# A change to a kernel

A Trainium2 kernel in Tile. Each change is traced through the code before it is run; then its result is given, and at the end why.

## The inputs

From the reference program:

~~~python
D_MODEL = 1024
BATCH = 1
SEQ = 1024
DEPTH = 1
DEC_BATCH = 8
DEC_SEQ = 8
PAST_LEN = 8192
PAGE_SIZE = 128
PLE_DIM = 256
D_FF = 2816
NORM_EPS = 1e-6
GDN_HEADS = 4
GDN_DK = 128
GDN_DV = 128
GDN_CONV = 4
GDN_CHUNK = 64
SWA_HEADS = 8
SWA_KV_HEADS = 2
SWA_HD = 64
WINDOW = 128
ROT_DIM = SWA_HD // 4
ROPE_THETA = 500000.0
GDN_QK_W = GDN_HEADS * GDN_DK
GDN_V_W = GDN_HEADS * GDN_DV
GDN_CONV_W = 2 * GDN_QK_W + GDN_V_W
SWA_Q_W = SWA_HEADS * SWA_HD
SWA_KV_W = SWA_KV_HEADS * SWA_HD
MIX_W = GDN_V_W + SWA_Q_W
IN_SIZES = (GDN_CONV_W, GDN_V_W, GDN_HEADS, GDN_HEADS, SWA_Q_W, SWA_KV_W, SWA_KV_W)
IN_W = sum(IN_SIZES)
kernel_name = 'hymba_gdn_swa_macaron_decode_step'
_first_inputs = setup_inputs
_narrow_inputs = setup_inputs
~~~

The reference program's inputs, by name, type and shape:

~~~text
x_prompt: float32 [1, 1024, 1024]
x_sample: float32 [8, 8, 1024]
state_gdn: float32 [1, 8, 4, 128, 128]
state_conv: float32 [1, 8, 3, 1536]
cache_swa_k: float32 [1, 8, 128, 2, 64]
cache_swa_v: float32 [1, 8, 128, 2, 64]
p_prompt: float32 [1, 1, 1024, 256]
p_sample: float32 [1, 8, 8, 256]
norm_ffn1: float32 [1, 1024]
ffn1_gu: float32 [1, 1024, 5632]
ffn1_down: float32 [1, 2816, 1024]
norm_mix: float32 [1, 1024]
w_in: float32 [1, 1024, 2824]
conv_w: float32 [1, 4, 1536]
a_log: float32 [1, 4]
dt_bias: float32 [1, 4]
gdn_norm: float32 [1, 128]
sinks: float32 [1, 8]
w_out: float32 [1, 1024, 1024]
norm_ffn2: float32 [1, 1024]
ffn2_gu: float32 [1, 1024, 5632]
ffn2_down: float32 [1, 2816, 1024]
norm_ple: float32 [1, 1024]
ple_proj: float32 [1, 256, 1024]
ple_gate: float32 [1, 1024, 1024]
norm_final: float32 [1024]
~~~

## The kernel

This version passes the check below. Parts that the changes do not touch are left out, as marked.

~~~python
from contextlib import ExitStack
import numpy as np
import concourse.bass as bass
import concourse.tile as tile
from concourse import mybir
from concourse._compat import with_exitstack
F32 = mybir.dt.float32
F32R = mybir.dt.float32r
I32 = mybir.dt.int32
AF = mybir.ActivationFunctionType
ALU = mybir.AluOpType
AX = mybir.AxisListType
PSUM = bass.MemoryType.PSUM
DRAM = bass.MemoryType.DRAM
P = 128
D = 1024
KD = D // P
SEQ = 1024
DB = 8
DT = 8
NS = DB * DT
NT = SEQ + NS
DFF = 2816
NF = DFF // P
NCH = 9
WIN = 128
PLE = 256
EPS = 1e-6
QW = NT // 4
HW = NT // 2
CH = [(i * QW, QW) for i in range(4)]
# ... lines 32 to 34 left out
BL = 32
G_F1, G_MIX, G_F2, G_PLE, G_FIN, G_GDN, G_CONV = 0, 8, 16, 24, 32, 40, 41
# ... lines 37 to 40 left out
CHAIN = ("so", "lv", "lvs", "pre", "go", "out", "qs")
OPT = dict(m=2, a=1, c=1, g=2, t=2, pkk0=1, pkk1=2, pdc0=0, pdc1=0, plv00=0, plv01=1, plv10=0, plv11=2, plv20=0, plv21=1, plv30=0,
# ... lines 43 to 45 left out
def _tables():
# ... lines 47 to 60 left out
    for half in range(2):
        new = np.where((kb == half * 4 + rb) & (kt <= rt), 0.0, NEG)
        items.append((f"dec{half}", np.concatenate([old, new], axis=1)))
    cols, off, at = [], {}, 0
# ... lines 65 to 80 left out
    return np.eye(P, dtype=np.float32), np.concatenate(cols, axis=1), off, rope, lower
def _lay_in(i):
    def columns(m):
        return m.reshape(NT, -1, P).transpose(2, 1, 0)
    def units(w):
# ... lines 86 to 91 left out
    wo = i["w_out"][0]
    wo = np.concatenate([wo[:512], wo[512:].reshape(2, 4, 64, D).transpose(1, 0, 2, 3).reshape(512, D)])
# ... lines 94 to 97 left out
    out = dict(
        x=columns(np.concatenate([i["x_prompt"][0], i["x_sample"].reshape(NS, D)])),
        p=columns(np.concatenate([i["p_prompt"][0, 0], i["p_sample"][0].reshape(NS, PLE)])),
        gu1=units(i["ffn1_gu"][0]), gu2=units(i["ffn2_gu"][0]),
        dn1=i["ffn1_down"][0].reshape(NF, P, D), dn2=i["ffn2_down"][0].reshape(NF, P, D),
# ... lines 103 to 128 left out
def decoder_layer(ctx: ExitStack, tc: tile.TileContext, mix_off, a, o):
    nc = tc.nc
    V, S, T, G = nc.vector, nc.scalar, nc.tensor, nc.gpsimd
    dr = ctx.enter_context(tc.tile_pool(name="dr", bufs=1, space=DRAM))
    def pool(st, name, bufs, side="left", space=None):
        kw = dict(space=space) if space is not None else dict(side=side)
        return st.enter_context(tc.tile_pool(name=name, bufs=bufs, reuse_waits="tile", **kw))
    cst = pool(ctx, "cst", 1)
    wr = pool(ctx, "wr", 4)
    wh = pool(ctx, "wh", 2)
    hs = pool(ctx, "hs", 3)
    xs = pool(ctx, "xs", 1)
    ident = cst.tile([P, P], F32, name="ident")
    ones_r = cst.tile([P, P], F32R, name="ones")
    ones = ones_r.bitcast(F32)
    vecs = cst.tile([P, NVEC], F32, name="vecs")
    gates, filled, fill = [], [0], [False]
    def mm(out, lhsT, rhs, start=True, stop=True):
        i = T.matmul(out, lhsT=lhsT, rhs=rhs, start=start, stop=stop)
        if fill[0] and OPT["q"]:
            at = filled[0] // OPT["q"]
            if at < len(gates):
                tc.add_manual_dep(i.ins, gates[at], NOSYNC, reason="fills the time up to the next step of the state")
                filled[0] += 1
        return i
# ... lines 154 to 159 left out
        V.tensor_scalar(out=y.bitcast(I32), in0=v.bitcast(I32), scalar1=-0.5, scalar2=float(0x5F3759DF),
                        op0=ALU.mult, op1=ALU.add)
        for _ in range(3):
# ... lines 163 to 166 left out
    def split(hi, lo, src, eng=V):
        S.copy(hi, src)
        eng.tensor_tensor(out=lo, in0=src, in1=hi.bitcast(F32), op=ALU.subtract)
    def raw_unit(src, cols=1024):
        raw = wr.tile([P, 1024], F32, tag="raw", name="raw")[:, :cols]
        nc.sync.dma_start(out=raw, in_=src)
        return raw
    def unit(src, eng=V):
        raw = raw_unit(src)
        w = wh.tile([P, 2, 1024], F32R, tag="t", name="t")
        split(w[:, 0], w[:, 1], raw, eng)
        return w[:, 0], w[:, 1]
    def acc3(ps, parts):
        n = len(parts)
        for idx, (whi, wlo, xhi, xlo) in enumerate(parts):
            mm(ps, whi, xhi, start=idx == 0, stop=False)
            mm(ps, whi, xlo, start=False, stop=False)
            mm(ps, wlo, xhi, start=False, stop=idx == n - 1)
    def blocks(w, n=KD):
        return [(w[0][:, k * P : (k + 1) * P], w[1][:, k * P : (k + 1) * P]) for k in range(n)]
    nc.scalar.dma_start(out=vecs, in_=a["vecs"])
    nc.scalar.dma_start(out=ident, in_=a["ident"])
    V.tensor_scalar(out=ones_r, in0=ident, scalar1=0.0, scalar2=1.0, op0=ALU.mult, op1=ALU.add)
    def slot(p, tag, shape, dtype=F32, name="s"):
        return p.tile([P] + shape, dtype, tag=tag, name=name)
    class Norm:
        def __init__(self, h, gcol):
            self.rows, self.gcol = h, gcol
            self.parts, self.acc = {}, [xs.tile([P, HW], F32, tag=f"r{c}", name=f"r{c}") for c in range(2)]
        def row(self, c, k, tp):
            src = self.rows[:, k, c * HW : (c + 1) * HW]
            g = vecs[:, self.gcol + k : self.gcol + k + 1]
            x = self.parts[c, k] = slot(xs, f"{'ab'[c]}{k}", [2, HW], F32R, "xn")
            S.activation(out=x[:, 0], in_=src, func=AF.Copy, scale=g)
            V.scalar_tensor_tensor(out=x[:, 1], in0=src, scalar=g, in1=x[:, 0].bitcast(F32), op0=ALU.mult, op1=ALU.subtract)
            if k == 0:
                S.activation(out=self.acc[c], in_=src, func=AF.Square)
            else:
# ... lines 205 to 230 stand in the diff
                                    scalar1=1.0 / D, scalar2=EPS, op0=ALU.mult, op1=ALU.add)
            r = rsqrt(cst, v, [P, nt], "nr")
# ... lines 233 to 259 stand in the diff
        wp = pool(up, tag + "w", 1, "right")
        tp = pool(up, tag + "t", 2, "right")
        ps = pool(up, tag + "ps", 8, space=PSUM)
        X, H = {}, {}
        PLACES = ([(xs, f"a{k}") for k in range(8)] + [(ys, f"y{k}") for k in range(6)],
                  [(ys, f"y{k}") for k in range(6, 14)] + [(xs, f"b{k}") for k in range(6)])
        def operands(c):
            if c == 0:
                hq = [[slot(ys, f"y{6 + 2 * i + j}", [KH, QW], name="hq") for j in range(2)] for i in range(2)]
            else:
                hq = [wh.tile([P, KD, QW], F32, tag="t", name="hq") for _ in range(2)]
                hq = [[h[:, :KH], h[:, KH:]] for h in hq]
            H[c] = hq
            for i in range(2):
                t0 = (2 * c + i) * QW
                for j in range(2):
                    for k in range(0, KH, 2 if c == 0 and i == 0 and not before else KH):
                        n = 2 if c == 0 and i == 0 and not before else KH
                        nc.sync.dma_start(out=hq[i][j][:, k : k + n], in_=src[:, j * KH + k : j * KH + k + n, t0 : t0 + QW])
            yield
            acc = tp.tile([P, HW], F32, tag="acc", name="acc", bufs=1)
            for i, eng in enumerate((G, V)):
# ... lines 282 to 293 stand in the diff
            places = dict(zip([(o, q) for o in ("B11", "B21", "B22", "T1", "T2", "T4", "T3") for q in range(2)], PLACES[c]))
            x = X[c] = {}
            def parts(o, src, eng=V):
                x[o] = tuple(slot(*places[o, q], [KH, QW], F32R, "hl"[q] + o) for q in range(2))
                split(*x[o], src, eng)
            for i in range(2):
                for j in range(2):
# ... lines 301 to 306 stand in the diff
                        parts("B22", hq[i][j], G)
                    yield
            (b11, b21), (b12, b22) = hq
# ... lines 310 to 344 stand in the diff
                I[c]["act"] = hs.tile([P, HW], F32, tag="row", name="act")
                I[c]["o0"], I[c]["o1"] = I[c]["act"][:, :QW], I[c]["act"][:, QW:]
            def product(i, *then):
                for c in cs2:
                    pt_ = ps.tile([P, 512], F32, tag="m", name="p" + WOPS[i])[:, :QW]
                    (wh_, wl), (xh, xl) = w[WOPS[i]], X[c][OPS[i]]
                    acc3(pt_, [(wh_[:, j * P : (j + 1) * P], wl[:, j * P : (j + 1) * P], xh[:, j], xl[:, j]) for j in range(KH)])
                    for out, x in then:
                        if x is None:
# ... lines 354 to 359 stand in the diff
                S.activation(out=I[c]["s0"], in_=I[c]["s0"], func=AF.Silu)
            product(2, ("u2", "p1"))
            product(3, ("u3", "u2"))
            product(4, ("o0", "u3"))
            for c in cs2:
                G.tensor_tensor(out=I[c]["o0"], in0=I[c]["s0"], in1=I[c]["o0"], op=ALU.mult)
            product(5, ("u3", "u3"), ("u2", "u2"))
            product(6, ("s1", "u2"))
            for c in cs2:
# ... lines 369 to 387 stand in the diff
                    g, x = vecs[:, gcol + k : gcol + k + 1], H[0][i][k // KH][:, k % KH]
                    hi, lo = (plain[k][:, q, i * QW : (i + 1) * QW] for q in range(2))
                    S.activation(out=hi, in_=x, func=AF.Copy, scale=g)
                    V.scalar_tensor_tensor(out=lo, in0=x, scalar=g, in1=hi.bitcast(F32), op0=ALU.mult, op1=ALU.subtract)
            def plain_product(w, i, name):
                pp_ = ps.tile([P, 512], F32, tag="m", name=name)[:, :QW]
                s = slice(i * QW, (i + 1) * QW)
                acc3(pp_, [w[k] + (plain[k][:, 0, s], plain[k][:, 1, s]) for k in range(KD)])
                return pp_
            def finish(f, i, act, pg_, pu):
                r, tg, tu = H["r", 0][:, i * QW : (i + 1) * QW], temp("p1"), temp("u2")
                V.tensor_tensor(out=tg, in0=pg_, in1=r, op=ALU.mult)
                S.activation(out=tg, in_=tg, func=AF.Silu)
                V.tensor_tensor(out=tu, in0=pu, in1=r, op=ALU.mult)
                G.tensor_tensor(out=act[:, i * QW : (i + 1) * QW], in0=tu, in1=tg, op=ALU.mult)
# ... lines 403 to 413 stand in the diff
            next(steps)
# ... lines 415 to 472 stand in the diff
                            xh, xl = (x[:, j, i * QW : (i + 1) * QW] for j in range(2))
# ... lines 474 to 481 stand in the diff
                        V.scalar_tensor_tensor(out=hm, in0=pd[m][i], scalar=0.5, in1=hm, op0=ALU.mult, op1=ALU.add)
                    end(c, q * KH + m)
        return st, end
    w_in = a["w_in"]
    scrH, scrO = (dr.tile([P, KD, NT], F32, name=n) for n in ("scrH", "scrO"))
    scrT = dr.tile([8, P, NT], F32, name="scrT")
    scrK = dr.tile([NT, 2, 512], F32, name="scrK")
# ... lines 489 to 492 left out
    scrD = dr.tile([NCH, P, 4, P], F32, name="scrD")
    scrY = dr.tile([NCH, P, 4, P], F32, name="scrY")
    scrZ = dr.tile([4, P, NT], F32, name="scrZ")
    scrQ = dr.tile([4, P, SEQ], F32, name="scrQ")
    scrG = dr.tile([8, P, NT], F32, name="scrG")
    def after(gcol, store=None):
        def start(h1, ps, fp, ys):
            nm = Norm(h1, gcol)
            def row(c, k):
# ... lines 502 to 513 stand in the diff
    pps = pool(ppst, "pps", OPT["m"], space=PSUM)
    pa = pool(ppst, "ppa", OPT["a"], space=PSUM)
    pc_ = pool(ppst, "ppc", OPT["c"], space=PSUM)
    pg = pool(ppst, "ppg", OPT["g"], space=PSUM)
    pw = pt = pool(ppst, "ppt", OPT["t"], space=PSUM)
# ... lines 519 to 521 left out
    pp = pool(rtop, "pp", 2, "right")
    mp = pool(rtop, "mp", 1, "right")
    def B(i, shape, name, dtype=F32):
        return big.tile([P] + shape, dtype, tag=f"b{i}", name=name)
    ctile = mp.tile([P, a["mixc"].shape[1]], F32, name="ctile")
    nc.sync.dma_start(out=ctile, in_=a["mixc"])
    def C(name):
        at, n = mix_off[name]
        return ctile[:, at : at + n]
    lmask = mp.tile([P, P + NS], F32R, name="lmask")
    lraw = B(12, [P + NS], "lraw")
    nc.sync.dma_start(out=lraw, in_=a["lower"])
    G.tensor_copy(lmask, lraw)
    ksT = mp.tile([P, NT], F32, name="ksT")
    vtok = mp.tile([P, NCH, P], F32, name="vtok")
    cs = {n: mp.tile([P, NCH, 4], F32, name="cs" + n) for n in ("sA", "nk", "kd", "egcn", "egc", "egl", "eq", "g")}
    gp = mp.tile([P, 2, NCH, 4], F32R, name="gp")
    eglS = mp.tile([P, DB, 4], F32, name="eglS")
    cvt_ = B(13, [12, 51], "cvt")
    cvs, cvo = cvt_[:, :, :24], cvt_[:, :, 24:]
    qd = mp.tile([P, DB, 4, DT], F32, name="qd")
    ss = mp.tile([P, NCH, 8], F32, name="ss")
    ab = mp.tile([P, NCH, 8], F32, name="ab")
    nc.scalar.dma_start(out=cvs, in_=a["sconv"])
    V.memset(ss, 1.0)
    V.memset(ab, 0.0)
    def proj_ps(ci, early):
# ... lines 549 to 585 stand in the diff
        G.memset(pre[:, 0:3], 0.0)
        G.tensor_copy(pre_s[:, :, 0:3], cvs[:, m].rearrange("p (b j) -> p b j", j=3))
        def ev_pre(pm, c0, wd, r):
            n = min(wd, SEQ - c0)
            V.tensor_tensor(out=pre[:, 3 + c0 : 3 + c0 + n], in0=pm[:, :n], in1=r[:, :n], op=ALU.mult)
# ... lines 591 to 597 stand in the diff
            wj = vecs[:, G_CONV + 12 * j + m : G_CONV + 12 * j + m + 1]
            for dst, src in ((cv[:, :SEQ], pre[:, j : j + SEQ]), (cv_s, pre_s[:, :, j : j + DT])):
                if j == 0:
                    S.activation(out=dst, in_=src, func=AF.Copy, scale=wj)
                else:
                    V.scalar_tensor_tensor(out=dst, in0=src, scalar=wj, in1=dst, op0=ALU.mult, op1=ALU.add)
# ... lines 604 to 610 stand in the diff
        if m >= 4:
            tok = B((14, 15)[m % 2], [8, P], "tok")
            tokS = B(16, [P], "tokS")[:NS]
        for t0 in range(0, NCH, 4):
            nt = min(4, NCH - t0)
            n = P if t0 < 8 else NS
            ptk = pt.tile([P, 4, P], F32, tag="t", name="ptk")
            for q in range(nt):
                T.transpose(ptk[:n, q], cv[:, (t0 + q) * P : (t0 + q) * P + n], ident)
            if m < 8:
                for q in range(nt):
                    junk = pp.tile([P, P], F32, tag="junk", name="junk", bufs=1)
                    S.activation(out=junk[:n], in_=ptk[:n, q], func=AF.Square, accum_out=ss[:n, t0 + q, m : m + 1])
            if m >= 4:
                if t0 < 8:
                    S.copy(tok[:, t0 : t0 + 4], ptk)
# ... lines 627 to 633 left out
        V.tensor_tensor(out=out, in0=x, in1=y, op=op)
    def scalars():
        tmp = B(12, [14, NCH, 4], "ctmp")
        x, t, s, s2, q, beta, sk, sV = (tmp[:, i] for i in range(8))
        tt(x, ab[:, :, 0:4], bc(vecs[:, G_DT : G_DT + 4], 1, NCH), ALU.add)
        V.scalar_tensor_tensor(out=t, in0=x, scalar=-1.0, in1=x, op0=ALU.mult, op1=ALU.max)
        S.activation(out=t, in_=t, func=AF.Exp, scale=-1.0)
        V.tensor_scalar(out=s, in0=t, scalar1=2.0, scalar2=None, op0=ALU.add)
# ... lines 642 to 644 left out
        V.tensor_scalar(out=q, in0=s2, scalar1=1.0 / 19.0, scalar2=None, op0=ALU.mult)
        for d in (17, 15, 13, 11, 9, 7, 5, 3):
            V.scalar_tensor_tensor(out=q, in0=q, scalar=1.0 / d, in1=s2, op0=ALU.add, op1=ALU.mult)
        V.scalar_tensor_tensor(out=q, in0=q, scalar=1.0, in1=s, op0=ALU.add, op1=ALU.mult)
        V.tensor_scalar(out=x, in0=x, scalar1=0.0, scalar2=None, op0=ALU.max)
        V.scalar_tensor_tensor(out=x, in0=q, scalar=2.0, in1=x, op0=ALU.mult, op1=ALU.add)
# ... lines 651 to 653 left out
        V.scalar_tensor_tensor(out=g, in0=x, scalar=-1.0, in1=bc(ea, 1, NCH), op0=ALU.mult, op1=ALU.mult)
        split(gp[:, 0], gp[:, 1], g)
        S.activation(out=beta, in_=ab[:, :, 4:8], func=AF.Exp, scale=-1.0)
        V.tensor_scalar(out=beta, in0=beta, scalar1=1.0, scalar2=None, op0=ALU.add)
        V.reciprocal(beta, beta)
        V.tensor_scalar(out=sk, in0=ss[:, :, 4:8], scalar1=EPS, scalar2=None, op0=ALU.add)
# ... lines 660 to 677 left out
        for dst, at in ((cs["egc"], 0), (cs["kd"], 64)):
# ... lines 679 to 684 left out
        V.tensor_scalar(out=cs["egcn"], in0=cs["egc"], scalar1=-1.0, scalar2=None, op0=ALU.mult)
    def q_scalars():
        V.tensor_scalar(out=cs["eq"], in0=ss[:, :, 0:4], scalar1=EPS, scalar2=128.0 * EPS, op0=ALU.add, op1=ALU.mult)
    def ntok(c):
        return P if c < 8 else NS
    def gps(name, w=P, key=None):
        at = OPT[key or name]
        return (pg, pa, pc_, pt, pps)[at].tile([P, 4, P], F32, tag="gactm"[at], name=name)[:, :, :w]
    def stage1(c):
        n, t0 = ntok(c), c * P
# ... lines 695 to 705 left out
        V.tensor_tensor(out=dec, in0=dec, in1=bc(Uc, 1, 4), op=ALU.mult)
# ... lines 707 to 739 left out
        V.tensor_tensor(out=t.rearrange("p h (b r) -> p h b r", b=nb), in0=bc(xc, 2, nb),
                        in1=bc(bc(m, 1, 4), 3, n // nb), op=ALU.mult)
    def load_x(t, c):
        n, src, q0, bl = (P, scrX, 4 * c, BL) if c < 8 else (NS, scrXs, 0, DT)
# ... lines 744 to 747 left out
    def levels(cs2, b0):
# ... lines 749 to 767 left out
        for b in (32, 64):
# ... lines 769 to 786 left out
            else:
                for j in R2:
                    pE, _ = bank(j, b)
# ... lines 790 to 798 left out
    def prep(s, c):
        n, t0 = ntok(c), c * P
# ... lines 801 to 822 left out
        return dict(c=c, n=n, t0=t0, v=v_, q=qk[:, :4], k=qk[:, 4:], qW=qk, XT=XT, KQ=KQ, kd=kd, vw=vw, oo=X[:n, 0], ot=Y[:, 0, :, :n])
    St = [None]
    stt = []
    def chain(I):
# ... lines 827 to 830 left out
        S1 = stt[0][:, c % 2]
# ... lines 832 to 867 left out
    def outp(I, alone=False):
# ... lines 869 to 880 left out
        V.scalar_tensor_tensor(out=mo, in0=mo, scalar=1.0 / P, in1=cs["eq"][:n, c], op0=ALU.mult, op1=ALU.add)
        ro = rsqrt(pp, mo, [n, 4], "ro")
        V.tensor_tensor(out=oo, in0=oo, in1=bc(ro, 2, P), op=ALU.mult)
        px = gps("pxg", n)
# ... lines 885 to 889 left out
    def sample_a(I, hh, slot):
# ... lines 891 to 893 left out
        pb = gps("pb").rearrange("p h q -> p (h q)")[:, : 2 * NS].rearrange("p (b w t) -> p b w t", w=2, t=DT)
# ... lines 895 to 898 left out
        G.tensor_tensor(out=S0, in0=S0, in1=bc(eglS[:, :, hh], 2, P), op=ALU.mult)
# ... lines 900 to 908 left out
        V.tensor_tensor(out=vm, in0=bc(I["vw"][:, hh], 1, DB), in1=bc(C("bm8")[:NS], 2, P), op=ALU.mult)
# ... lines 910 to 920 left out
        rot = pp.tile([P, NT], F32, tag="cv", name="rot")
# ... lines 922 to 925 left out
        G.tensor_tensor(out=rot, in0=rot, in1=trig[1], op=ALU.mult)
        V.tensor_tensor(out=x, in0=x, in1=trig[0], op=ALU.mult)
        V.tensor_tensor(out=dst, in0=x, in1=rot, op=ALU.add)
    def swa_k(w):
        xk = pp.tile([P, NT], F32, tag="pre", name="xk")
# ... lines 931 to 933 left out
    def swa_v(w):
        xv = pp.tile([P, NT], F32, tag="pre", name="xv")
        proj(w, plain(xv))
        for t0 in range(0, NCH, 4):
            nt = min(4, NCH - t0)
# ... lines 939 to 947 left out
        xq = pp.tile([P, NT], F32, tag="pre", name="xq")
# ... lines 949 to 952 left out
    def small(name, shape):
        return pp.tile([P] + shape, F32, tag=name, name=name)
    def softmax_out(e, mx, den, skc):
        V.tensor_tensor(out=e, in0=skc, in1=mx, op=ALU.subtract)
        S.activation(out=e, in_=e, func=AF.Exp)
        V.tensor_tensor(out=e, in0=e, in1=den, op=ALU.add)
# ... lines 959 to 980 left out
        V.tensor_scalar(out=nmx, in0=mx, scalar1=-1.0, scalar2=None, op0=ALU.mult)
# ... lines 982 to 986 left out
    def swa_b(g, u, sk, sc, pT, lo, mx, den, e, late):
# ... lines 988 to 992 left out
        for q in range(2):
            k0 = lo[q] // P
            px = bank("px", [2, 2, P], "px")
# ... lines 996 to 1008 left out
        V.tensor_tensor(out=os.rearrange("p q (k d) -> p q k d", k=2), in0=po, in1=bc(rd, 3, 64), op=ALU.mult)
        px = bank("pxo", [2, P], "pxo")
# ... lines 1011 to 1015 left out
    def swa(g, u, slot):
        wait.append(swa_a(g, u, slot))
        if len(wait) > 1:
            swa_b(*wait.pop(0))
    def swa_end():
        while wait:
            swa_b(*wait.pop(0))
# ... lines 1023 to 1031 left out
    def swa_sample(half, slot):
# ... lines 1033 to 1047 left out
        V.tensor_scalar(out=nmx, in0=mx, scalar1=-1.0, scalar2=None, op0=ALU.mult)
# ... lines 1049 to 1051 left out
        px = pw.tile([P, 2, 2, P], F32, tag="t", name="pxd")
# ... lines 1053 to 1065 left out
        V.tensor_tensor(out=os, in0=po, in1=bc(rd, 2, 64), op=ALU.mult)
# ... lines 1067 to 1072 left out
    def z_tile(m, w):
        cv = pp.tile([P, NT], F32, tag="cv", name="cvz")
        proj(w, plain(cv))
        S.activation(out=cv, in_=cv, func=AF.Silu)
        nc.scalar.dma_start(out=scrZ[m], in_=cv)
    def mix_split(k, late):
        c0, c1 = (HW, NT) if late else (0, HW)
        gt = pp.tile([P, NT], F32, tag="pre", name="gt")[:, c0:c1]
        nc.sync.dma_start(out=gt, in_=scrG[k, :, c0:c1])
        if k < 4:
            zt = pp.tile([P, NT], F32, tag="cv", name="zt")[:, c0:c1]
            nc.sync.dma_start(out=zt, in_=scrZ[k, :, c0:c1])
            (G if OPT["zp"] else V).tensor_tensor(out=gt, in0=gt, in1=zt, op=ALU.mult)
        x = oh[late, k] = slot(xs, f"{'ab'[late]}{k}", [2, HW], F32R, "oh")
        split(x[:, 0], x[:, 1], gt)
    def out_half(m, w, late, ps):
        w = blocks(w)
        row = hs.tile([P, HW], F32, tag="row", name="row")
        c0 = HW * late
        nc.sync.dma_start(out=row, in_=scrH[:, m, c0 : c0 + HW])
        for i in range(2):
            po = ps.tile([P, 512], F32, tag="m", name="pf")[:, :QW]
            s = slice(i * QW, (i + 1) * QW)
            fill[0] = True
            acc3(po, [w[k] + tuple(oh[late, k][:, j, s] for j in range(2)) for k in range(KD)])
            fill[0] = False
# ... lines 1099 to 1105 stand in the diff
    def go(c):
        chain(I[c])
    def out(c):
        outp(I[c], c == 0)
    def pre(i, c):
        I[c] = prep(i, c)
# ... lines 1112 to 1118 stand in the diff
            swa_q(m - 16, w)
        elif m == 20:
            trig = load_rope()
            swa_k(w)
        else:
            swa_v(w)
# ... lines 1125 to 1134 left out
    ops = dict(co=lambda m: conv_out(m, cvt[m]), sc=scalars, qs=q_scalars, s1=stage1, so=solve,
               lv=lambda i, b: levels((2 * i, 2 * i + 1), b), lvs=levels_sample, pre=lambda c, b: pre(b, c), go=go, out=out,
               end=end_state, cvo=conv_state, swa=swa, swe=swa_end, swl=swa_load, sws=swa_sample, sa=sam_a, sb=sam_b,
               so8=sam_out, ml=mix_split)
    first_tile = next(x[1] for x in ORDER if x[0] == "T")
    todo = [x for x in ORDER if x[0] in ("T", "wo")]
    rows_done = [x[1] for x in todo if x[0] == "wo"]
    todo += [("wf", m) for m in rows_done[:-2]]
    tiles = [x[1] for x in todo if x[0] == "T"]
    def weight(x):
        with tc.high_priority(OPT["hw"]) if OPT["hw"] else ExitStack():
            return unit((w_in if x[0] == "T" else a["w_out"])[x[1]], eng=G if OPT["wp"] and x[0] == "T" else V)
    ws = [weight(x) for x in todo[:2]]
    todo = todo[2:]
# ... lines 1149 to 1161 stand in the diff
                kept.append((x[0], w))
            else:
                next_weight()
        else:
            ahead = OPT["hc"] if op in CHAIN else OPT["hs"]
            with tc.high_priority(ahead) if ahead else ExitStack():
                ops[op](*x)
    for m in rows_done[:-2]:
        kept.append((m, None))
    def late_row(m, w):
        def go(ps):
            out_half(m, w or ws.pop(0), 1, ps)
            next_weight()
        return go
# ... lines 1176 to 1182 stand in the diff
    for k in range(kp):
        raw = slot(ys, f"y{k}", [NT], name="praw")
        nc.sync.dma_start(out=raw, in_=a["p"][:, k])
        for c in range(2):
            x = px[c, k] = slot(ys, f"y{2 + 2 * k + c}", [2, HW], F32R, "px")
            split(x[:, 0], x[:, 1], raw[:, c * HW : (c + 1) * HW], G)
    qws = []
    for j, i in enumerate((0, 4)):
        raw = wr.tile([P, 4, PLE], F32, tag="raw", name="qraw")
        nc.sync.dma_start(out=raw, in_=a["proj"][i : i + 4].rearrange("m p c -> p m c"))
        qw = [slot(ys, f"y{6 + 2 * j + q}", [4, PLE], F32R, "qw") for q in range(2)]
        split(*qw, raw)
        qws += [[(qw[0][:, m, k * P : (k + 1) * P], qw[1][:, m, k * P : (k + 1) * P]) for k in range(kp)] for m in range(4)]
    fa = slot(ys, "y10", [NT], name="fa")
    def ple(m, qs):
        gw = blocks(unit(a["gate"][m]))
        def product(q):
            pp_ = ps.tile([P, 512], F32, tag="m", name="pg")[:, :QW]
            acc3(pp_, [gw[k] + nm.x(q, k) for k in range(KD)])
            return pp_
        def finish(q, pg):
            s, i = slice(q * QW, (q + 1) * QW), slice(q % 2 * QW, q % 2 * QW + QW)
            pq = ps.tile([P, 512], F32, tag="m", name="pq")[:, :QW]
            acc3(pq, [qws[m][k] + (px[q // 2, k][:, 0, i], px[q // 2, k][:, 1, i]) for k in range(kp)])
            tg = fp.tile([P, QW], F32, tag="tmp", name="tg")
            V.tensor_tensor(out=tg, in0=pg, in1=nm.r(q), op=ALU.mult)
            S.activation(out=tg, in_=tg, func=AF.Sigmoid)
            V.tensor_tensor(out=tg, in0=tg, in1=pq, op=ALU.mult)
            V.tensor_tensor(out=h1[:, m, s], in0=h1[:, m, s], in1=tg, op=ALU.add)
            sq = fa[:, s] if m == 0 else fp.tile([P, HW], F32, tag="sq", name="sq")[:, :QW]
            S.activation(out=sq, in_=h1[:, m, s], func=AF.Square)
            if m:
# ... lines 1215 to 1223 stand in the diff
        s = slice(q * QW, (q + 1) * QW)
        for k in ks:
            hk = h1[:, k, s]
            g = vecs[:, G_FIN + k : G_FIN + k + 1]
            if k in pool_rows:
                G.tensor_tensor(out=hk, in0=hk, in1=nm.r(q), op=ALU.mult)
                S.activation(out=hk, in_=hk, func=AF.Copy, scale=g)
            else:
                V.scalar_tensor_tensor(out=hk, in0=hk, scalar=g, in1=nm.r(q) if r is None else r, op0=ALU.mult, op1=ALU.mult)
# ... lines 1233 to 1253 stand in the diff
    import concourse.bacc as bacc
    from concourse.bass_utils import run_bass_kernel_spmd
    nc = bacc.Bacc("TRN2", target_bir_lowering=False, num_devices=1, dynamic_dma_scratch_size=1024)
    arrays = _lay_in(inputs)
    arrays["ident"], arrays["mixc"], mix_off, arrays["rope"], arrays["lower"] = _tables()
    aps = {n: nc.dram_tensor("in_" + n, x.shape, mybir.dt.from_np(x.dtype), kind="ExternalInput").ap() for n, x in arrays.items()}
# ... lines 1260 to 1264 left out
~~~

## The check

Each version is built for the chip and then run in the instruction-level simulator with its race detector on. The run must end, and the outputs must be finite and agree with the reference within bounds. A version can fail by a data race, a semaphore race, a deadlock, NaN or inf, wrong values, a read of memory that it has not written, or a refusal by the build. The simulator fills memory that was never written with NaN and refuses most reads of bytes that still belong to an earlier tile. Tile gives a tile its slot at its first write; tiles of one tag take their slots in the order in which the code first writes them, while other ready work may be reordered; a deadlock over slots is found when the kernel is built.

## Change 1, to the kernel above

~~~diff
--- before.py
+++ after.py
@@ -205,26 +205,28 @@
                 sq = tp.tile([P, HW], F32, tag="sq", name="sq")
                 S.activation(out=sq, in_=src, func=AF.Square)
                 G.tensor_tensor(out=self.acc[c], in0=self.acc[c], in1=sq, op=ALU.add)
-        def sums(self, c, ps, tp):
-            for i, r in enumerate(rms(ps, tp, self.acc[c])):
+        def roots(self, c, ps, tag, dgs):
+            self.spread = roots(ps, tag, dgs, self.acc[c])
+        def sums(self, c):
+            for i, r in enumerate(self.spread()):
                 S.copy(self.acc[c][:, i * QW : (i + 1) * QW], r)
         def x(self, q, k):
             s = slice(q % 2 * QW, q % 2 * QW + QW)
             return self.parts[q // 2, k][:, 0, s], self.parts[q // 2, k][:, 1, s]
         def r(self, q):
             return self.acc[q // 2][:, q % 2 * QW : q % 2 * QW + QW]
-    def rms(ps, tp, acc):
+    def roots(ps, tag, dgs, acc):
         w = acc.shape[-1]
         nt = (w + P - 1) // P
         full = w // P
+        pss = ps.tile([P, 512], F32, tag=tag, name="pss")
+        for t in range(nt):
+            n = min(P, w - t * P)
+            mm(pss[:n, 2 * t : 2 * t + 2], acc[:, t * P : t * P + n], ones[:, 0:2])
         with tc.high_priority():
-            pss = ps.tile([P, 512], F32, tag="m", name="pss")
             v = cst.tile([P, NTT], F32, tag="nv", name="nv", bufs=2)[:, :nt]
             if w % P:
                 V.memset(v, 1.0)
-            for t in range(nt):
-                n = min(P, w - t * P)
-                mm(pss[:n, 2 * t : 2 * t + 2], acc[:, t * P : t * P + n], ones[:, 0:2])
             for n, t0, t1 in ((P, 0, full), (w % P, full, nt)):
                 if t1 > t0:
                     V.tensor_scalar(out=v[:n, t0:t1], in0=pss[:n, : 2 * nt].rearrange("p (t two) -> p t two", two=2)[:, t0:t1, 0],
@@ -233,27 +235,29 @@
             parts = cst.tile([P, 2, NTT], F32R, tag="np", name="np", bufs=2)[:, :, :nt]
             V.tensor_copy(parts[:, 0], r)
             V.tensor_tensor(out=parts[:, 1], in0=r, in1=parts[:, 0].bitcast(F32), op=ALU.subtract)
-            dgs = []
             for q, eng in enumerate((V, G)):
-                dg = tp.tile([P, HW], F32R, tag=f"dg{q}", name="dg", bufs=1)[:, :w]
+                dg = dgs[q] = dgs[q][:, :w]
                 rq = parts[:, q].bitcast(F32)
                 eng.tensor_tensor(out=dg[:, : full * P].rearrange("p (t q) -> p t q", q=P), in0=bc(ident, 1, full),
                                   in1=bc(rq[:, :full], 2, P), op=ALU.mult)
                 if full < nt:
                     eng.tensor_tensor(out=dg[:, full * P :], in0=ident[:, : w % P],
                                       in1=rq[:, full:].to_broadcast([P, w % P]), op=ALU.mult)
-                dgs.append(dg)
+        def spread():
             pbs = []
             for i in range(w // QW):
-                pb = ps.tile([P, 512], F32, tag="m", name="pb")[:, :QW]
+                pb = ps.tile([P, 512], F32, tag=tag, name="pb")[:, :QW]
                 for q in range(2):
                     mm(pb, ones_r, dgs[q][:, i * QW : (i + 1) * QW], start=q == 0, stop=q == 1)
                 pbs.append(pb)
-        return pbs
+            return pbs
+        return spread
+    def diagonals(tp):
+        return [tp.tile([P, HW], F32R, tag=f"dg{q}", name="dg", bufs=1) for q in range(2)]
     scrU = dr.tile([NF, P, NT], F32, name="scrU")
     OPS = ("B11", "B21", "T2", "T3", "T4", "T1", "B22")
     WOPS = ("A11", "A12", "S2", "S3", "A22", "S1", "S4")
-    HEAD = 3
+    HEAD = 4
     def ffn(w_gu, w_dn, gcol, tag, src, alone, last, before=()):
         st, up = ExitStack(), ExitStack()
         ys = pool(st, tag + "y", 1, "right")
@@ -282,12 +286,16 @@
                 sq = [slot(*((ys, f"y{10 + j}") if c == 0 else (xs, f"b{6 + j}")), [KH, QW], name="sq") for j in range(2)]
                 for j in range(2):
                     S.activation(out=sq[j], in_=hq[i][j], func=AF.Square)
+                    if c:
+                        yield
                 eng.tensor_tensor(out=sq[0], in0=sq[0], in1=sq[1], op=ALU.add)
                 eng.tensor_tensor(out=sq[0][:, :2], in0=sq[0][:, :2], in1=sq[0][:, 2:], op=ALU.add)
                 eng.tensor_tensor(out=acc[:, i * QW : (i + 1) * QW], in0=sq[0][:, 0], in1=sq[0][:, 1], op=ALU.add)
             yield
+            spread = roots(ps, "m", diagonals(tp), acc)
+            yield
             r = tp.tile([P, HW], F32, tag="r", name="r", bufs=1)
-            for i, pb in enumerate(rms(ps, tp, acc)):
+            for i, pb in enumerate(spread()):
                 S.copy(r[:, i * QW : (i + 1) * QW], pb)
             H["r", c] = r
             yield
@@ -301,6 +309,9 @@
                     for k in range(KH):
                         V.scalar_tensor_tensor(out=hq[i][j][:, k], in0=hq[i][j][:, k], scalar=vecs[:, gcol + j * KH + k : gcol + j * KH + k + 1],
                                                in1=r[:, i * QW : (i + 1) * QW], op0=ALU.mult, op1=ALU.mult)
+                        if k == 1:
+                            yield
+                    yield
                     if i == 0:
                         parts(("B11", "B21")[j], hq[i][j])
                     elif j:
@@ -310,35 +321,40 @@
             def minus(out, p_, m_, eng=V):
                 eng.tensor_tensor(out=out, in0=p_, in1=m_, op=ALU.subtract)
             minus(b11, b12, b11)
+            yield
             parts("T1", b11)
             yield
             minus(b12, b22, b12, G)
+            yield
             parts("T3", b12, G)
             yield
             minus(b22, b22, b11)
+            yield
             parts("T2", b22)
             yield
             minus(b21, b21, b22)
+            yield
             parts("T4", b21)
         def weights(f):
             g, u = (raw_unit(w_gu[f + NF * i]) for i in range(2))
             (a11, a12), (a21, a22) = ((x[:, :512], x[:, 512:]) for x in (g, u))
+            s1 = wp.tile([P, 512], F32, tag="s1", name="s1")
             w = {o: tuple(wp.tile([P, 512], F32R, tag=q + o, name=q + o) for q in ("h", "l")) for o in WOPS}
+            G.tensor_tensor(out=s1, in0=a22, in1=a21, op=ALU.add)
+            G.tensor_tensor(out=a21, in0=a11, in1=a21, op=ALU.subtract)
             split(*w["A11"], a11)
             split(*w["A12"], a12)
-            split(*w["A22"], a22)
-            G.tensor_tensor(out=a22, in0=a22, in1=a21, op=ALU.add)
-            G.tensor_tensor(out=a21, in0=a11, in1=a21, op=ALU.subtract)
-            G.tensor_tensor(out=a11, in0=a22, in1=a11, op=ALU.subtract)
+            G.tensor_tensor(out=a11, in0=s1, in1=a11, op=ALU.subtract)
+            G.tensor_tensor(out=a12, in0=a12, in1=a11, op=ALU.subtract)
             split(*w["S2"], a11)
             split(*w["S3"], a21)
-            split(*w["S1"], a22)
-            G.tensor_tensor(out=a12, in0=a12, in1=a11, op=ALU.subtract)
+            split(*w["A22"], a22)
+            split(*w["S1"], s1)
             split(*w["S4"], a12)
             return w
         def temp(n):
             return tp.tile([P, QW], F32, tag=n, name=n)
-        def hidden(f, w, cs2):
+        def hidden(f, w, cs2, tick=None):
             I = {}
             for c in cs2:
                 I[c] = {n: temp(n) for n in ("p1", "u2", "u3", "s0", "s1")}
@@ -354,6 +370,8 @@
                             S.copy(I[c][out], pt_)
                         else:
                             V.tensor_tensor(out=I[c][out], in0=I[c][x], in1=pt_, op=ALU.add)
+                if tick is not None:
+                    tick()
             product(0, ("p1", None))
             product(1, ("s0", "p1"))
             for c in cs2:
@@ -369,19 +387,31 @@
                 S.activation(out=I[c]["s1"], in_=I[c]["s1"], func=AF.Silu)
                 V.tensor_tensor(out=I[c]["o1"], in0=I[c]["s1"], in1=I[c]["u3"], op=ALU.mult)
                 nc.scalar.dma_start(out=scrU[f, :, c * HW : (c + 1) * HW], in_=I[c]["act"])
+        def spaced(steps, n, total):
+            at = [0, 0]
+            def tick():
+                at[0] += 1
+                while at[1] < total * at[0] // n:
+                    next(steps, None)
+                    at[1] += 1
+            return tick
         first = 0
         steps = operands(0)
         if before:
+            next(steps)
+            tick = spaced(steps, 7, 21)
             for i, row in enumerate(before):
                 row(ps)
-                if i:
-                    next(steps, None)
-            w0 = weights(0)
+                if i == 6:
+                    w0 = weights(0)
+                tick()
             for _ in steps:
                 pass
         else:
             first = HEAD
+            gw = blocks(unit(w_gu[0]))
             next(steps)
+            uw = blocks(unit(w_gu[NF]))
             plain = [slot(xs, f"b{k}", [2, HW], F32R, "xp") for k in range(KD)]
             def plain_parts(i):
                 for k in range(KD):
@@ -403,11 +433,10 @@
                 if i:
                     nc.scalar.dma_start(out=scrU[f, :, :HW], in_=act)
             def both(f):
-                return blocks(unit(w_gu[f])), blocks(unit(w_gu[NF + f]))
-            acts = [hs.tile([P, HW], F32, tag="row", name="act") for _ in range(HEAD)]
-            gw = blocks(unit(w_gu[0]))
+                return blocks(unit(w_gu[f], G)), blocks(unit(w_gu[NF + f], G))
+            def row():
+                return hs.tile([P, HW], F32, tag="row", name="act")
             plain_parts(0)
-            uw = blocks(unit(w_gu[NF]))
             p0 = [(plain_product(gw, 0, "pg"), plain_product(uw, 0, "pu"))]
             plain_parts(1)
             p0.append((plain_product(gw, 1, "pg"), plain_product(uw, 1, "pu")))
@@ -415,58 +444,71 @@
             gw, uw = both(1)
             p1 = plain_product(gw, 0, "pg"), plain_product(uw, 0, "pu")
             next(steps)
+            next(steps)
+            acts = [row(), row()]
             for i in range(2):
                 finish(0, i, acts[0], *p0[i])
             finish(1, 0, acts[1], *p1)
             finish(1, 1, acts[1], plain_product(gw, 1, "pg"), plain_product(uw, 1, "pu"))
-            next(steps)
-            next(steps)
+            tick = spaced(steps, 2 * HEAD - 5, 17)
             for f in range(2, HEAD):
                 gw, uw = both(f)
+                act = row()
                 for i in range(2):
-                    finish(f, i, acts[f], plain_product(gw, i, "pg"), plain_product(uw, i, "pu"))
+                    tick()
+                    finish(f, i, act, plain_product(gw, i, "pg"), plain_product(uw, i, "pu"))
             for _ in steps:
                 pass
             w0 = weights(first)
         steps = operands(1)
+        next(steps)
+        tick = spaced(steps, 7 * (alone - first), 26)
         for f in range(first, alone):
-            hidden(f, w0, (0,))
-            next(steps, None)
+            hidden(f, w0, (0,), tick)
             w0 = weights(f + 1)
-            next(steps, None)
         for _ in steps:
             pass
         for f in range(alone, NF):
             hidden(f, w0, (0, 1))
             w0 = weights((f + 1) % NF)
+        ROOM = (PLACES[0] + PLACES[1][:8], [(xs, f"b{k}") for k in range(8)] + PLACES[0][8:] + PLACES[1][:8])
+        rows = {}
+        def down_row(c, f):
+            a_ = hs.tile([P, HW], F32, tag="row", name="a")
+            nc.sync.dma_start(out=a_, in_=scrU[f, :, c * HW : (c + 1) * HW])
+            x = rows[c, f] = slot(*ROOM[c][f], [2, HW], F32R, "xa")
+            split(x[:, 0], x[:, 1], a_)
+        units = {}
+        def down_unit(q, f):
+            raw = wr.tile([P, 2, 512], F32, tag="raw", name="raw")
+            nc.sync.dma_start(out=raw, in_=w_dn[f : f + 2, :, q * 512 : (q + 1) * 512].rearrange("f p c -> p f c"))
+            w2 = units[q, f] = wh.tile([P, 2, 2, 512], F32R, tag="t", name="t")
+            split(w2[:, 0], w2[:, 1], raw)
+        ahead = 14
         for f in range(alone):
             hidden(f, w0, (1,))
             if f + 1 < alone:
                 w0 = weights(f + 1)
+            if f == alone - 2:
+                down_unit(0, 0)
+            for k in range(ahead * f // alone, ahead * (f + 1) // alone):
+                down_row(0, k)
         up.close()
         h1 = pool(st, tag + "h", 1, "right").tile([P, KD, NT], F32, name="h")
         fp = pool(st, tag + "f", 2, "right")
         ps = pool(st, tag + "pd", 8, space=PSUM)
-        ROOM = (PLACES[0] + PLACES[1][:8], [(xs, f"b{k}") for k in range(8)] + PLACES[0][8:] + PLACES[1][:8])
         end = last(h1, ps, fp, ys)
         for c in range(2):
-            s = slice(c * HW, (c + 1) * HW)
-            parts = []
             for q in range(2):
                 pd = [[ps.tile([P, 512], F32, tag="m", name="pd")[:, :QW] for _ in range(2)] for m in range(KH)]
                 for f in range(NF):
-                    if f % 2 == 0:
-                        raw = wr.tile([P, 2, 512], F32, tag="raw", name="raw")
-                        nc.sync.dma_start(out=raw, in_=w_dn[f : f + 2, :, q * 512 : (q + 1) * 512].rearrange("f p c -> p f c"))
-                        w2 = wh.tile([P, 2, 2, 512], F32R, tag="t", name="t")
-                        split(w2[:, 0], w2[:, 1], raw)
-                    if q == 0:
-                        a_ = hs.tile([P, HW], F32, tag="row", name="a")
-                        nc.sync.dma_start(out=a_, in_=scrU[f, :, s])
-                        x = slot(*ROOM[c][f], [2, HW], F32R, "xa")
-                        split(x[:, 0], x[:, 1], a_)
-                        parts.append(x)
-                    x = parts[f]
+                    if f % 2 == 0 and (q, f) not in units:
+                        down_unit(q, f)
+                    if (c, f) not in rows:
+                        down_row(c, f)
+                    w2, x = units[q, f // 2 * 2], rows[c, f]
+                    if f % 2:
+                        units.pop((q, f - 1))
                     for m in range(KH):
                         for i in range(2):
                             wh_, wl = (w2[:, j, f % 2, m * P : (m + 1) * P] for j in range(2))
@@ -474,8 +516,11 @@
                             mm(pd[m][i], wh_, xh, start=f == 0, stop=False)
                             mm(pd[m][i], wh_, xl, start=False, stop=False)
                             mm(pd[m][i], wl, xh, start=False, stop=f == NF - 1)
-                    if f == 1 and q == 0:
+                    if f == 10 and q == 0:
+                        s = slice(c * HW, (c + 1) * HW)
                         nc.sync.dma_start(out=h1[:, :, s], in_=src[:, :, s])
+                    if c and not q and f in (6, 9):
+                        end.sums(f == 9)
                 for m in range(KH):
                     for i in range(2):
                         hm = h1[:, q * KH + m, (2 * c + i) * QW : (2 * c + i + 1) * QW]
@@ -502,12 +547,12 @@
                 nm.row(c, k, fp)
                 if store is not None:
                     nc.scalar.dma_start(out=store[:, k, c * HW : (c + 1) * HW], in_=h1[:, k, c * HW : (c + 1) * HW])
-                if k == KD - 1:
-                    nm.sums(c, ps, fp)
-            row.nm, row.env = nm, (h1, ps, fp, ys)
+            def sums(second):
+                nm.sums(0) if second else nm.roots(0, ps, "m", diagonals(fp))
+            row.nm, row.env, row.sums = nm, (h1, ps, fp, ys), sums
             return row
         return start
-    fst, nm = ffn(a["gu1"], a["dn1"], G_F1, "f1", a["x"], 10, after(G_MIX, scrH))
+    fst, nm = ffn(a["gu1"], a["dn1"], G_F1, "f1", a["x"], 14, after(G_MIX, scrH))
     nm = nm.nm
     fst.close()
     ppst = ExitStack()
@@ -549,37 +594,48 @@
         p, tag = (((pg, "g"), (pg, "g"), (pc_, "c"), (pa, "a"))[early + ci] if early + ci < 4 else (pps, "m"))
         return p.tile([P, 512], F32, tag=tag, name="pm")
     def proj(w, evac, early=4):
-        fill[0] = True
         ws = blocks(w)
-        for ci, (c0, wd) in enumerate(CH):
+        def part(ci):
+            fill[0] = True
+            c0, wd = CH[ci]
             pm = proj_ps(ci, early)[:, :wd]
             acc3(pm, [ws[k] + nm.x(ci, k) for k in range(KD)])
             evac(pm, c0, wd, nm.r(ci))
-        fill[0] = False
+            fill[0] = False
+        if joint[0] is not None:
+            joint[0].append(part)
+        else:
+            for ci in range(len(CH)):
+                part(ci)
+    joint = [None]
     def plain(dst):
         def ev(pm, c0, wd, r):
             V.tensor_tensor(out=dst[:, c0 : c0 + wd], in0=pm, in1=r, op=ALU.mult)
         return ev
     def logits():
-        abT = pp.tile([16, NT], F32, tag="pre", name="abT")
+        abT = B(16, [NT], "abT")[:16]
         raw = raw_unit(a["w_ab"].rearrange("p k f -> p (k f)"), 8 * KD).rearrange("p (k f) -> p k f", k=KD)
         w2 = mp.tile([P, KD, 16], F32R, name="w2")
         split(w2[:, :, :8], w2[:, :, 8:], raw)
-        for ci, (c0, wd) in enumerate(CH):
-            pm = proj_ps(ci, 0)[:16, :wd]
+        def part(ci):
+            c0, wd = CH[ci]
+            pm = proj_ps(ci % 2, 0)[:16, :wd]
             for k in range(KD):
                 hi, lo = nm.x(ci, k)
                 mm(pm, w2[:, k], hi, start=k == 0, stop=False)
                 mm(pm[:8], w2[:, k, :8], lo, start=False, stop=k == KD - 1)
             V.tensor_tensor(out=abT[:, c0 : c0 + wd], in0=pm, in1=nm.r(ci)[:16], op=ALU.mult)
-        px = pt.tile([P, 512], F32, tag="t", name="pa")
-        for t in range(NCH):
-            n = P if t < 8 else NS
-            T.transpose(px[:n, 16 * t : 16 * t + 16], abT[:, t * P : t * P + n], ident[:16, :16])
-        for n, t0, t1 in ((P, 0, 8), (NS, 8, 9)):
-            v = px[:n, 16 * t0 : 16 * t1].rearrange("p (t e) -> p t e", e=16)
-            V.tensor_copy(ab[:n, t0:t1], v[:, :, :8])
-            V.tensor_tensor(out=ab[:n, t0:t1], in0=ab[:n, t0:t1], in1=v[:, :, 8:], op=ALU.add)
+        def end():
+            px = pt.tile([P, 512], F32, tag="t", name="pa")
+            for t in range(NCH):
+                n = P if t < 8 else NS
+                T.transpose(px[:n, 16 * t : 16 * t + 16], abT[:, t * P : t * P + n], ident[:16, :16])
+            for n, t0, t1 in ((P, 0, 8), (NS, 8, 9)):
+                v = px[:n, 16 * t0 : 16 * t1].rearrange("p (t e) -> p t e", e=16)
+                V.tensor_copy(ab[:n, t0:t1], v[:, :, :8])
+                V.tensor_tensor(out=ab[:n, t0:t1], in0=ab[:n, t0:t1], in1=v[:, :, 8:], op=ALU.add)
+        joint[0].append(part)
+        return end
     def conv_in(m, w):
         pre = pp.tile([P, 3 + SEQ + DB * 11], F32, tag="pre", name="pre")
         pre_s = pre[:, 3 + SEQ :].rearrange("p (b t) -> p b t", b=DB)
@@ -591,7 +647,8 @@
             if n < wd:
                 V.tensor_tensor(out=pre_s[:, :, 3:11], in0=pm[:, n:].rearrange("p (b t) -> p b t", t=DT),
                                 in1=r[:, n:].rearrange("p (b t) -> p b t", t=DT), op=ALU.mult)
-        proj(w, ev_pre)
+        proj(w, ev_pre, 4 if joint[0] is None else 2 if m == first_tile else 4)
+        yield
         cv = pp.tile([P, NT], F32, tag="cv", name="cv")
         cv_s = cv[:, SEQ:].rearrange("p (b t) -> p b t", t=DT)
         for j in range(4):
@@ -604,7 +661,7 @@
         S.activation(out=cv, in_=cv, func=AF.Silu)
         G.tensor_copy(cvo[:, m, :3], pre[:, SEQ : SEQ + 3])
         G.tensor_copy(cvo[:, m, 3:].rearrange("p (b j) -> p b j", j=3), pre_s[:, :, 8:11])
-        return cv
+        cvt[m] = cv
     def conv_out(m, cv):
         if m < 8:
             nc.scalar.dma_start(out=scrT[m], in_=cv)
@@ -1099,7 +1156,6 @@
             dst = row[:, i * QW : (i + 1) * QW]
             V.tensor_tensor(out=dst, in0=dst, in1=po, op=ALU.add)
         nc.scalar.dma_start(out=scrO[:, m, c0 : c0 + HW], in_=row)
-    logits()
     cvt, I, sS = {}, {}, {}
     trig, wait, cache = None, [], []
     units = [0]
@@ -1112,7 +1168,8 @@
     def tile_(m, w):
         nonlocal trig
         if m < 12:
-            cvt[m] = conv_in(m, w)
+            for _ in conv_in(m, w):
+                pass
         elif m < 16:
             z_tile(m - 12, w)
         elif m < 20:
@@ -1149,13 +1206,34 @@
     def next_weight():
         if todo:
             ws.append(weight(todo.pop(0)))
+    joint[0] = []
+    lend = logits()
+    ends = [conv_in(m, w) for m, w in zip(tiles[:2], ws)]
+    for e in ends:
+        next(e)
+    parts_, joint[0] = joint[0], None
+    for half in range(2):
+        if half:
+            nm.roots(1, pt, "t", [B(b, [HW], "dg", F32R) for b in (14, 15)])
+        for i, part in enumerate(parts_):
+            if half and i == 1:
+                nm.sums(1)
+            for ci in (2 * half, 2 * half + 1):
+                part(ci)
+    lend()
+    early = dict(zip(tiles[:2], ends))
+    del ws[:2]
+    for _ in range(2):
+        next_weight()
     kept = []
     for op, *x in ORDER:
-        if op in ("T", "wo"):
+        if op == "T" and x[0] in early:
+            for _ in early[x[0]]:
+                pass
+        elif op in ("T", "wo"):
             w = ws.pop(0)
             if op == "T":
                 tile_(x[0], w)
-                tiles.pop()
             else:
                 out_half(x[0], w, 0, pps)
             if op == "wo" and x[0] in rows_done[-2:]:
@@ -1176,7 +1254,7 @@
     ppst.close()
     rtop.close()
     right.close()
-    fst, row = ffn(a["gu2"], a["dn2"], G_F2, "f2", scrO, 8, after(G_PLE), [late_row(*x) for x in kept])
+    fst, row = ffn(a["gu2"], a["dn2"], G_F2, "f2", scrO, 10, after(G_PLE), [late_row(*x) for x in kept])
     nm, (h1, ps, fp, ys) = row.nm, row.env
     kp = PLE // P
     px = {}
@@ -1215,9 +1293,11 @@
                 (V if m == KD - 1 else G).tensor_tensor(out=fa[:, s], in0=fa[:, s], in1=sq, op=ALU.add)
         for q, pg in [(q, product(q)) for q in qs]:
             finish(q, pg)
-    def final_r(q0, n):
-        r = rms(ps, fp, fa[:, q0 * QW : (q0 + n) * QW])
-        for i in range(n):
+    def final_roots(q0, n):
+        return roots(ps, "m", diagonals(fp), fa[:, q0 * QW : (q0 + n) * QW])
+    def final_r(q0, spread):
+        r = spread()
+        for i in range(len(r)):
             S.copy(nm.r(q0 + i), r[i])
         return r
     def final(q, ks, pool_rows, r=None):
@@ -1233,21 +1313,27 @@
             nc.sync.dma_start(out=o["y"][:, k, s], in_=hk)
     for m in range(KD):
         ple(m, (0, 1))
+        if m == 1:
+            nm.roots(1, ps, "m", diagonals(fp))
+        if m == 2:
+            nm.sums(1)
     rest = []
     for q in (2, 3):
         for m in range(KD):
             ple(m, (q,))
-            if m == 0:
-                final_r(*((0, 2) if q == 2 else (2, 1)))
+            if m == 1:
+                spread = final_roots(*((0, 2) if q == 2 else (2, 1)))
+            if m == 2:
+                final_r(0 if q == 2 else 2, spread)
                 rest = [(i, k) for i in ((0, 1) if q == 2 else (2,)) for k in range(KD)]
-            else:
-                for _ in range(3 if q == 2 else 2):
+            if m > 2:
+                for _ in range(4 if q == 2 else 2):
                     if rest:
                         i, k = rest.pop(0)
                         final(i, (k,), (0, 1, 3, 4, 6))
     for i, k in rest:
         final(i, (k,), ())
-    r = final_r(3, 1)
+    r = final_r(3, final_roots(3, 1))
     final(3, range(KD), (2, 5), r[0])
     fst.close()
 def kernel(**inputs):
~~~

### Trace

1. The hunks, in order.
 - `rms` becomes `roots` (PSUM `pss`, diagonals) plus `spread` (`pb`). `Norm.sums` calls `spread` and copies into `acc[c]`. HEAD goes 3→4.
 - `operands` gains yields and a roots step.
 - `weights` uses a new tile `s1` (2 KiB) and a new order.
 - `hidden` takes `tick`, and `spaced` paces the steps.
 - The head and `before` paths are repaced, with `row()` tiles of tag "row".
 - The down phase gets `down_row`/`down_unit` prefetch, h1 loads at f=10, and `end.sums` in c=1, q=0 at f=6 and 9.
 - `after` drops its sums. The first ffn has alone=14, the second 10.
 - `proj`, `logits` and `conv_in` become deferred parts. `abT` moves to b16.
 - A joint loop over halves is added, using dg in b14/b15 and PSUM tags g, c, a, m, t.
 - The PLE end splits roots and spread.

2. Weights. Old: a22+a21 in place; a11−a21; (a22+a21)−a11; a12−that. New: `s1` = a22+a21, a21 = a11−a21, then `split(*w["A11"], a11)` and A12 before a11 and a12 are overwritten. a11 = s1−a11, a12 = a12−a11. A22 is split from an untouched a22. The values agree, and every G operand is in SBUF.

3. Head PSUM, 8 slots of tag "m". Does the new step order overfill it? p0 takes 4 and p1 takes 2, `pss` is the 7th, and the `pb` tiles are the 8th and 9th. The ninth can use the slot of `pss`, released once V has read it into `v`, which needs nothing from `finish`. The slot demand closes. In the "row" tag (3 slots), acts[0], acts[1] and the f=2 tile fill it; f=3 waits for the store of acts[0], which depends only on earlier work.

4. Pacing. `spaced(steps, 3, 17)` is ticked 4 times: targets 5, 11, 17, 22, with `next(steps, None)` safe at exhaustion, and `for _ in steps` drains. X[0] is therefore complete before `hidden(4, ...)`. In the second ffn, `next(steps)` loads only the first half of scrO (c=0). Those rows come from `out_half(x[0], w, 0, pps)`, emitted earlier. The late rows write columns from 544 on, so no overlap arises. Operands go to a* and y*, while the late `oh` sits in b*. That is disjoint.

5. Prefetch. `down_row(0, k)` runs for k=0..13 during the c=1-only loop. It uses ROOM[0][0..13] = PLACES[0], the tiles of X[0], last read by `hidden(21, w0, (0, 1))`. scrU columns 0..543 are written for all f by then: in the first ffn 0..3 by `finish`, 4..21 by `hidden`; in the second all by `hidden`. `down_unit(0, 0)` takes a `wh` slot after the hq of c=1 is spent. `units.pop((q, f - 1))` at odd f forces a new load for c=1. Correct data throughout.

6. Down-phase PSUM. With four 128-column blocks, `pd` has 4×2 = 8 tiles, all 8 slots of "m", open from f=0 to 21. At c=1, q=0, f=6 `end.sums(False)` makes `pss` in the same tag. Does it deadlock? `pss` gets a slot only when one pd has been evacuated. The matmuls of f=7..21 and the evacuation of q=0 need neither `pss` nor acc[0]: `end(1, m)` builds acc[1] and the parts of c=1. Being ready work, they can be scheduled ahead. The later pd tiles of q=1 follow `pss` and two `pb`, all of which then find slots. No cycle appears, though the placement gains little and leaves some doubt about how the scheduler behaves.

7. Who normalises the second half for the mixer? The old row called `nm.sums(c, ps, fp)` at k=7 for both c. Now `sums` treats only c=0, in the down phase. For c=1 acc[1] leaves the ffn holding `S.activation(... func=AF.Square)` plus the G additions: a per-partition sum of eight squares, not the reciprocal root. The two remaining operations are `nm.roots(1, pt, "t", ...)` and `nm.sums(1)` in the joint loop.

8. The joint loop by hand. `joint[0] = []`; `lend = logits()` runs first, and it ends with `joint[0].append(part)`. Then the two `next(e)` append conv parts through `proj`. So parts_ = [logits, conv tile 0, conv tile 1].
 - half=0: i=0,1,2 with ci=0,1. These read nm.r(0), nm.r(1), both in acc[0], already normalised by step 6's calls.
 - half=1: `nm.roots(1, ...)` reads acc[1] and builds diagonals in b14/b15. i=0: the test `if half and i == 1` is false, so the logits part runs for ci=2 and 3. i=1: `nm.sums(1)` overwrites acc[1], then conv tile 0. i=2: conv tile 1.

9. Is the i=0 read harmless? The part executes `V.tensor_tensor(out=abT[:, c0 : c0 + wd], in0=pm, in1=nm.r(ci)[:16], op=ALU.mult)`. nm.r(2) is `acc[1][:, 0:272]`, nm.r(3) the rest. The dependency tracker orders this read before the later `S.copy` into acc[1], a write after read, so it faithfully delivers the sum of squares. Could the matmul's evacuation be traced later? No: it is in the same `part(ci)` body. Columns 544..1087 of abT are thus scaled by a sum of squares, different on each of the 16 partitions. No later line rewrites abT; `lend()` transposes it into `ab`, and `scalars` builds the decay g and beta from it.

10. Remaining joint resources. Logits use `proj_ps(ci % 2, 0)`, the two "g" slots; the first tile with early 2 uses c, a, then m; the second uses m. The VectorE reads of PSUM take one PSUM input. b16 needs at least 4352 bytes per partition, abT being released before tokS; the total cannot be formed. `del ws[:2]` with two `next_weight` matches two skipped pops, and cvt[m] is set when the generator resumes.

11. PLE end. `nm.roots(1, ...)` at m=1 and `nm.sums(1)` at m=2 precede every q=2,3 `ple`. `final_r(0, ...)` at m=2 precedes the first `final` at m>2. q=2 offers 20 slots for 16 rows, q=3 10 for 8. Here the order is right, unlike step 8.

12. Weighing. The logits of tokens 544..1087, prompt and decode, are certain on every schedule to be multiplied by an unnormalised quantity. The memory was written, so no unwritten read arises, and the accesses are ordered, so no race. Softplus and the sigmoid form mostly keep the gates finite, but the decays and betas differ grossly, which reaches y and the states. The slot wait of step 6 is the lesser doubt. Wrong finite values are the expected first failure.

Verdict before the run: it gives wrong values (chance of passing: 4 in 100).

### Result

The version produced NaN or inf.

~~~text
NonfiniteError: dt.float32@ab_9275_set+4:[[72, 128], [8, 9], [1, 4]]_acted has 1023 nonfinite elements, 22.200520833333336%
~~~

## Trying a fix

Steps 8 and 9 found it. The nonfinite result is `S.activation(out=beta, in_=ab[:, :, 4:8], func=AF.Exp, scale=-1.0)`: 128·9·4 = 4608 values, 1023 nonfinite. Logits scaled by sums of squares overflow `Exp` where strongly negative; `nm.sums(1)` must precede the logits part.

~~~diff
--- before.py
+++ after.py
@@ -1217,5 +1217,5 @@
             nm.roots(1, pt, "t", [B(b, [HW], "dg", F32R) for b in (14, 15)])
         for i, part in enumerate(parts_):
-            if half and i == 1:
+            if half and i == 0:
                 nm.sums(1)
             for ci in (2 * half, 2 * half + 1):
~~~

All three parts of the second half now read reciprocal roots from `acc[1]`. `pss` and two `pb` tiles share the two "t" slots; the second `pb` waits only for the VectorE read of `pss`, so no cycle arises. No memory is added. The first feed-forward already ran under the slot order doubted in step 6, and the PLE order holds by hand. What remains is a hidden fault after the gates, in the mixer, the second feed-forward or the ending. Chance of passing: 86 in 100.

The patched version passed the check.

The pass confirms the order of `nm.sums(1)` as the fault; the patched version was not run on a chip. The patch cures it and keeps the joint loop. The logits matmuls for ci=2 and 3 no longer stand, in code order, between the building of the diagonals and the matmuls that spread them. No run tested the other hunks alone.

## Why change 1 failed

The deciding rule comes from the code: `sums` must precede the first read of `r`, because both share `acc[c]` and ordered accesses do not make the value the right one. Before the change, the row callback called `nm.sums(c, ps, fp)` at k = KD - 1 for both halves, inside the feed-forward, so `logits()` always met reciprocal roots.

A chip would be harmed too (not run): it executes the same multiply. Infinity plus one, then `V.reciprocal`, could hide as beta near zero, but every affected logit stays wrongly scaled.

The trace in hindsight. Steps 7 to 9 reached the cause. Step 12 failed: "Softplus and the sigmoid form mostly keep the gates finite" was assumed for both halves of `ab`. It holds for the decay's exponential, where `op0=ALU.mult, op1=ALU.max` forms the absolute value before `AF.Exp` with `scale=-1.0`. The beta line has no such guard, and fp32 overflows once a logit falls below about -88.7. The check names NaN or inf as a failure, and the message reports it on the result of this activation, so a later reciprocal that returns a finite beta does not help. The size of a logit multiplied by a sum of eight squares, rather than by a reciprocal root, was never estimated.

The doubt in step 6 over `end.sums` while eight `pd` tiles hold tag "m" is not a fault that the check finds: the patched version keeps those lines and passes. The other counts rechecked hold: ticks 5, 11, 17, 22, and 20 and 10 final slots.

To carry over. When a change defers a normalisation until after some consumers are issued, check that each consumer of the scale comes after it, and follow a wrongly scaled value through every operation that can overflow, such as an unguarded `AF.Exp`, before choosing between wrong values and inf.
